# Start-up of the two-block kernel: input and rope loads issued from the scalar engine's queue, an early small activation, and a reordered first pass of rest and square on the vector engine

A Trainium2 kernel in raw Bass, reviewed for correctness before it was run.

## The reference

~~~python
import jax, jax.numpy as jnp
from jax import lax
import numpy as np
D_MODEL = 1024
BATCH = 1
SEQ = 512
DEPTH = 2
HEAD_DIM = 64
ROPE_THETA = 10000.0
EPS = 1e-6
NEG_INF = -1e30
Q_BLOCK = 128
MLA_HEADS = 8
MLA_Q_RANK = 256
MLA_KV_RANK = 128
MLA_NOPE_DIM = 64
MLA_ROPE_DIM = 32
MLA_V_DIM = 64
DIL_PATTERNS = ((128, 1), (512, 4), (2048, 16))
DIL_HEADS_PER_GROUP = 4
DIL_HEADS = DIL_HEADS_PER_GROUP * len(DIL_PATTERNS)
BAND_BLOCK = 128
NA_HEADS = 8
NA_KH = 8
NA_KW = 16
GRID_W = 64
N_BRANCH = 3
D_FF = -(-(8 * D_MODEL) // (3 * 256)) * 256
A_COLS = MLA_Q_RANK + MLA_KV_RANK + MLA_ROPE_DIM
B_COLS = 3 * DIL_HEADS * HEAD_DIM
C_COLS = 3 * NA_HEADS * HEAD_DIM
G_COLS = N_BRANCH * D_MODEL
IN_COLS = A_COLS + B_COLS + C_COLS + G_COLS
IN_SPLITS = (MLA_Q_RANK, MLA_Q_RANK + MLA_KV_RANK, A_COLS, A_COLS + B_COLS, A_COLS + B_COLS + C_COLS)
A_OUT = MLA_HEADS * MLA_V_DIM
B_OUT = DIL_HEADS_PER_GROUP * HEAD_DIM
C_OUT = NA_HEADS * HEAD_DIM
def rms_norm(x, g):
    xf = x.astype(jnp.float32)
    y = xf * lax.rsqrt(jnp.mean(xf * xf, axis=-1, keepdims=True) + EPS)
    return (y * g.astype(jnp.float32)).astype(x.dtype)
def rope_tables(seq_len, dim):
    pos = jnp.arange(seq_len, dtype=jnp.float32)
    inv = jnp.power(ROPE_THETA, -jnp.arange(0, dim, 2, dtype=jnp.float32) / dim)
    ang = pos[:, None] * inv[None, :]
    return jnp.cos(ang), jnp.sin(ang)
def apply_rope(x, cos, sin):
    xf = x.astype(jnp.float32)
    x1, x2 = jnp.split(xf, 2, axis=-1)
    return jnp.concatenate([x1 * cos - x2 * sin, x2 * cos + x1 * sin], axis=-1).astype(x.dtype)
def mla_mixer(c_q, c_kv, k_rope, g_q, g_kv, w_uq, w_ukv):
    B, S = c_q.shape[0], c_q.shape[1]
    q = (rms_norm(c_q, g_q) @ w_uq).reshape(B, S, MLA_HEADS, MLA_NOPE_DIM + MLA_ROPE_DIM)
    kv = (rms_norm(c_kv, g_kv) @ w_ukv).reshape(B, S, MLA_HEADS, MLA_NOPE_DIM + MLA_V_DIM)
    cos, sin = rope_tables(S, MLA_ROPE_DIM)
    q_nope = q[..., :MLA_NOPE_DIM]
    q_rope = apply_rope(q[..., MLA_NOPE_DIM:], cos[:, None], sin[:, None])
    k_nope, v = kv[..., :MLA_NOPE_DIM], kv[..., MLA_NOPE_DIM:]
    k_rope = apply_rope(k_rope, cos, sin)
    scale = (MLA_NOPE_DIM + MLA_ROPE_DIM) ** -0.5
    nb = S // Q_BLOCK
    def to_blocks(t):
        return t.reshape(B, nb, Q_BLOCK, *t.shape[2:]).swapaxes(0, 1)
    def attend(blk):
        qn, qr = blk
        s = (jnp.einsum('bqhd,bkhd->bhqk', qn, k_nope, preferred_element_type=jnp.float32)
             + jnp.einsum('bqhr,bkr->bhqk', qr, k_rope, preferred_element_type=jnp.float32)) * scale
        p = jax.nn.softmax(s, axis=-1).astype(v.dtype)
        return jnp.einsum('bhqk,bkhd->bqhd', p, v)
    o = lax.map(attend, (to_blocks(q_nope), to_blocks(q_rope)))
    return o.swapaxes(0, 1).reshape(B, S, A_OUT)
def banded_attention(q, k, v, radius):
    N, L, H, D = q.shape
    nb = -(-L // BAND_BLOCK)
    Lp = nb * BAND_BLOCK
    kw = BAND_BLOCK + 2 * radius
    qb = jnp.pad(q, ((0, 0), (0, Lp - L), (0, 0), (0, 0))).reshape(N, nb, BAND_BLOCK, H, D)
    pad_k = ((0, 0), (radius, Lp - L + radius), (0, 0), (0, 0))
    idx = jnp.arange(nb)[:, None] * BAND_BLOCK + jnp.arange(kw)[None, :]
    kb = jnp.pad(k, pad_k)[:, idx]
    vb = jnp.pad(v, pad_k)[:, idx]
    s = jnp.einsum('ncqhd,nckhd->nchqk', qb, kb, preferred_element_type=jnp.float32) * (D ** -0.5)
    qpos = jnp.arange(nb)[:, None] * BAND_BLOCK + jnp.arange(BAND_BLOCK)[None, :]
    kpos = (idx - radius)[:, None, :]
    mask = (jnp.abs(qpos[:, :, None] - kpos) <= radius) & (kpos >= 0) & (kpos < L)
    s = jnp.where(mask[None, :, None], s, NEG_INF)
    m = jnp.max(s, axis=-1, keepdims=True)
    e = jnp.exp(s - m)
    den = jnp.sum(e, axis=-1, keepdims=True)
    p = (e / den).astype(v.dtype)
    lse = (m + jnp.log(den))[..., 0]
    o = jnp.einsum('nchqk,nckhd->ncqhd', p, vb).reshape(N, Lp, H, D)[:, :L]
    lse = lse.transpose(0, 1, 3, 2).reshape(N, Lp, H)[:, :L]
    return o, lse
def dilated_mixer(q, k, v):
    B, S = q.shape[0], q.shape[1]
    H, D = DIL_HEADS_PER_GROUP, HEAD_DIM
    outs, lses = [], []
    for g, (window, dilation) in enumerate(DIL_PATTERNS):
        hs = slice(g * H, (g + 1) * H)
        L = S // dilation
        def split(t):
            return t[:, :, hs].reshape(B, L, dilation, H, D).swapaxes(1, 2).reshape(B * dilation, L, H, D)
        o, lse = banded_attention(split(q), split(k), split(v), window // (2 * dilation))
        outs.append(o.reshape(B, dilation, L, H, D).swapaxes(1, 2).reshape(B, S, H, D))
        lses.append(lse.reshape(B, dilation, L, H).swapaxes(1, 2).reshape(B, S, H))
    alpha = jax.nn.softmax(jnp.stack(lses), axis=0).astype(q.dtype)
    o = jnp.einsum('gbsh,gbshd->bshd', alpha, jnp.stack(outs))
    return o.reshape(B, S, B_OUT)
def neighbourhood_mixer(q, k, v, rpb):
    B, S, H, D = q.shape
    rows = S // GRID_W
    kh = min(NA_KH, rows)
    r = jnp.arange(rows)
    c = jnp.arange(GRID_W)
    rs = jnp.clip(r - kh // 2, 0, rows - kh)
    cs = jnp.clip(c - NA_KW // 2, 0, GRID_W - NA_KW)
    key_cols = cs[:, None] + jnp.arange(NA_KW)[None, :]
    dc = key_cols - c[:, None] + (NA_KW - 1)
    scale = D ** -0.5
    def attend_row(inp):
        q_row, r0, r_i = inp
        key_rows = r0 + jnp.arange(kh)
        idx = key_rows[None, :, None] * GRID_W + key_cols[:, None, :]
        kg = k[:, idx].reshape(B, GRID_W, kh * NA_KW, H, D)
        vg = v[:, idx].reshape(B, GRID_W, kh * NA_KW, H, D)
        dr = key_rows - r_i + (NA_KH - 1)
        bias = rpb[:, dr[None, :, None], dc[:, None, :]].reshape(H, GRID_W, kh * NA_KW)
        s = jnp.einsum('bchd,bcnhd->bhcn', q_row, kg, preferred_element_type=jnp.float32) * scale
        s = s + bias.astype(jnp.float32)[None]
        p = jax.nn.softmax(s, axis=-1).astype(v.dtype)
        return jnp.einsum('bhcn,bcnhd->bchd', p, vg)
    q_rows = q.reshape(B, rows, GRID_W, H, D).swapaxes(0, 1)
    o = lax.map(attend_row, (q_rows, rs, r))
    return o.swapaxes(0, 1).reshape(B, S, C_OUT)
def first_inputs(seed: int = 0) -> dict:
    key = jax.random.key(seed)
    ks = jax.random.split(key, 17)
    def normal(k, shape, fan_in):
        return jax.random.normal(k, shape, jnp.float32) * (fan_in ** -0.5)
    def gain(k, shape):
        return 1.0 + 0.01 * jax.random.normal(k, shape, jnp.float32)
    return {
        'x': jax.random.normal(ks[0], (BATCH, SEQ, D_MODEL), jnp.float32),
        'w_in': normal(ks[1], (DEPTH, D_MODEL, IN_COLS), D_MODEL),
        'g_mix': gain(ks[2], (DEPTH, D_MODEL)),
        'g_q': gain(ks[3], (DEPTH, MLA_Q_RANK)),
        'g_kv': gain(ks[4], (DEPTH, MLA_KV_RANK)),
        'w_uq': normal(ks[5], (DEPTH, MLA_Q_RANK, MLA_HEADS * (MLA_NOPE_DIM + MLA_ROPE_DIM)), MLA_Q_RANK),
        'w_ukv': normal(ks[6], (DEPTH, MLA_KV_RANK, MLA_HEADS * (MLA_NOPE_DIM + MLA_V_DIM)), MLA_KV_RANK),
        'rpb': 0.1 * jax.random.normal(ks[7], (DEPTH, NA_HEADS, 2 * NA_KH - 1, 2 * NA_KW - 1), jnp.float32),
        'w_pa': normal(ks[8], (DEPTH, A_OUT, D_MODEL), A_OUT),
        'w_pb': normal(ks[9], (DEPTH, B_OUT, D_MODEL), B_OUT),
        'w_pc': normal(ks[10], (DEPTH, C_OUT, D_MODEL), C_OUT),
        'w_o': normal(ks[11], (DEPTH, D_MODEL, D_MODEL), D_MODEL),
        'g_ffn': gain(ks[12], (DEPTH, D_MODEL)),
        'w1': normal(ks[13], (DEPTH, D_MODEL, D_FF), D_MODEL),
        'w3': normal(ks[14], (DEPTH, D_MODEL, D_FF), D_MODEL),
        'w2': normal(ks[15], (DEPTH, D_FF, D_MODEL), D_FF),
        'g_final': gain(ks[16], (D_MODEL,)),
    }
def first_block(x, w_in, g_mix, g_q, g_kv, w_uq, w_ukv, rpb, w_pa, w_pb, w_pc, w_o, g_ffn, w1, w3, w2, g_final):
    B, S = x.shape[0], x.shape[1]
    cos_b, sin_b = rope_tables(S, HEAD_DIM)
    for l in range(DEPTH):
        h = rms_norm(x, g_mix[l])
        proj = h @ w_in[l]
        c_q, c_kv, k_r, qkv_b, qkv_c, gate_logits = jnp.split(proj, IN_SPLITS, axis=-1)
        y_a = mla_mixer(c_q, c_kv, k_r, g_q[l], g_kv[l], w_uq[l], w_ukv[l])
        qkv_b = qkv_b.reshape(B, S, 3, DIL_HEADS, HEAD_DIM)
        q_b = apply_rope(qkv_b[:, :, 0], cos_b[:, None], sin_b[:, None])
        k_b = apply_rope(qkv_b[:, :, 1], cos_b[:, None], sin_b[:, None])
        y_b = dilated_mixer(q_b, k_b, qkv_b[:, :, 2])
        qkv_c = qkv_c.reshape(B, S, 3, NA_HEADS, HEAD_DIM)
        y_c = neighbourhood_mixer(qkv_c[:, :, 0], qkv_c[:, :, 1], qkv_c[:, :, 2], rpb[l])
        gates = jax.nn.sigmoid(gate_logits.astype(jnp.float32)).astype(x.dtype).reshape(B, S, N_BRANCH, D_MODEL)
        merged = (gates[:, :, 0] * (y_a @ w_pa[l])
                  + gates[:, :, 1] * (y_b @ w_pb[l])
                  + gates[:, :, 2] * (y_c @ w_pc[l]))
        x = x + merged @ w_o[l]
        h = rms_norm(x, g_ffn[l])
        x = x + (jax.nn.silu(h @ w1[l]) * (h @ w3[l])) @ w2[l]
    return rms_norm(x, g_final)
ATTN_W = D_MODEL // 2
N_Q_HEADS = ATTN_W // HEAD_DIM
N_KV_HEADS = N_Q_HEADS // 4
GQA_GROUP = N_Q_HEADS // N_KV_HEADS
KV_W = N_KV_HEADS * HEAD_DIM
CONV_W = D_MODEL // 4
CONV_HEADS = CONV_W // HEAD_DIM
CONV_K = 3
FFT_W = D_MODEL // 4
FFT_GROUP_DIM = 64
FFT_GROUPS = FFT_W // FFT_GROUP_DIM
MIX_W = ATTN_W + CONV_W + FFT_W
IN_SIZES = (ATTN_W, KV_W, KV_W, ATTN_W, CONV_W, CONV_W, CONV_W, CONV_W, FFT_W, FFT_W)
IN_W = sum(IN_SIZES)
ROPE_HALF = HEAD_DIM // 2
RMS_EPS = 1e-6
LN_EPS = 1e-5
DEEPNORM_ALPHA = (2 * DEPTH) ** 0.25
DEEPNORM_BETA = (8 * DEPTH) ** -0.25
ADA_SCALE = 0.1
def _layer_norm(x, eps):
    xf = x.astype(jnp.float32)
    mu = jnp.mean(xf, axis=-1, keepdims=True)
    xc = xf - mu
    var = jnp.mean(xc * xc, axis=-1, keepdims=True)
    return (xc * lax.rsqrt(var + eps)).astype(x.dtype)
def _rms_norm(x, gain):
    xf = x.astype(jnp.float32)
    y = xf * lax.rsqrt(jnp.mean(xf * xf, axis=-1, keepdims=True) + RMS_EPS)
    return (y * gain.astype(jnp.float32)).astype(x.dtype)
def _axial_angles(seq_len):
    rows = seq_len // GRID_W
    row_pos = jnp.repeat(jnp.arange(rows, dtype=jnp.float32), GRID_W)
    col_pos = jnp.tile(jnp.arange(GRID_W, dtype=jnp.float32), rows)
    inv_freq = 1.0 / (ROPE_THETA ** (jnp.arange(0, ROPE_HALF, 2, dtype=jnp.float32) / ROPE_HALF))
    return row_pos[:, None] * inv_freq, col_pos[:, None] * inv_freq
def _rope_half(x, ang):
    cos = jnp.cos(ang)[:, None, :].astype(x.dtype)
    sin = jnp.sin(ang)[:, None, :].astype(x.dtype)
    x1, x2 = jnp.split(x, 2, axis=-1)
    return jnp.concatenate([x1 * cos - x2 * sin, x2 * cos + x1 * sin], axis=-1)
def _axial_rope(x, row_ang, col_ang):
    xr, xc = jnp.split(x, 2, axis=-1)
    return jnp.concatenate([_rope_half(xr, row_ang), _rope_half(xc, col_ang)], axis=-1)
def _attention(q, k, v):
    b, s = q.shape[0], q.shape[1]
    nb = s // Q_BLOCK
    scale = HEAD_DIM ** -0.5
    qg = q.reshape(b, nb, Q_BLOCK, N_KV_HEADS, GQA_GROUP, HEAD_DIM).transpose(1, 0, 2, 3, 4, 5)
    def block(qb):
        scores = jnp.einsum('bqkgd,bskd->bkgqs', qb, k,
                            preferred_element_type=jnp.float32) * scale
        p = jax.nn.softmax(scores, axis=-1).astype(v.dtype)
        return jnp.einsum('bkgqs,bskd->bqkgd', p, v)
    o = lax.map(block, qg)
    return o.transpose(1, 0, 2, 3, 4, 5).reshape(b, s, ATTN_W)
def _short_conv(u, w):
    s = u.shape[1]
    pad = CONV_K // 2
    up = jnp.pad(u, ((0, 0), (pad, pad), (0, 0)))
    return sum(up[:, j:j + s, :] * w[j] for j in range(CONV_K))
def _fourier(u, f_mix):
    b, s = u.shape[0], u.shape[1]
    ug = u.reshape(b, s, FFT_GROUPS, FFT_GROUP_DIM).astype(jnp.float32)
    f = jnp.fft.fft2(ug, axes=(1, 3), norm='ortho').real.astype(u.dtype)
    f = jnp.einsum('bsgc,gcd->bsgd', f, f_mix)
    return f.reshape(b, s, FFT_W)
def _split_indices():
    return np.cumsum(np.array(IN_SIZES))[:-1].tolist()
def second_inputs(seed: int = 0) -> dict:
    key = jax.random.key(seed)
    ks = jax.random.split(key, 12)
    f32 = jnp.float32
    x = jax.random.normal(ks[0], (BATCH, SEQ, D_MODEL), f32)
    c = jax.random.normal(ks[1], (BATCH, D_MODEL), f32)
    w_ada = jax.random.normal(ks[2], (DEPTH, D_MODEL, 3 * D_MODEL), f32) * (D_MODEL ** -0.5) * ADA_SCALE
    b_ada = jax.random.normal(ks[3], (DEPTH, 3 * D_MODEL), f32) * 0.01
    w_in = jax.random.normal(ks[4], (DEPTH, D_MODEL, IN_W), f32) * (D_MODEL ** -0.5)
    q_gain = 1.0 + 0.05 * jax.random.normal(ks[5], (DEPTH, HEAD_DIM), f32)
    k_gain = 1.0 + 0.05 * jax.random.normal(ks[6], (DEPTH, HEAD_DIM), f32)
    conv_w = jax.random.normal(ks[7], (DEPTH, CONV_K, CONV_W), f32) * (CONV_K ** -0.5)
    f_mix = jax.random.normal(ks[8], (DEPTH, FFT_GROUPS, FFT_GROUP_DIM, FFT_GROUP_DIM), f32) * (FFT_GROUP_DIM ** -0.5)
    w_out = jax.random.normal(ks[9], (DEPTH, MIX_W, D_MODEL), f32) * (MIX_W ** -0.5) * DEEPNORM_BETA
    ln_g = 1.0 + 0.05 * jax.random.normal(ks[10], (DEPTH, D_MODEL), f32)
    ln_b = 0.01 * jax.random.normal(ks[11], (DEPTH, D_MODEL), f32)
    return {"x": x, "c": c, "w_ada": w_ada, "b_ada": b_ada, "w_in": w_in,
            "q_gain": q_gain, "k_gain": k_gain, "conv_w": conv_w, "f_mix": f_mix,
            "w_out": w_out, "ln_g": ln_g, "ln_b": ln_b}
def second_block(x, c, w_ada, b_ada, w_in, q_gain, k_gain, conv_w, f_mix, w_out, ln_g, ln_b):
    b, s, _ = x.shape
    row_ang, col_ang = _axial_angles(s)
    split_idx = _split_indices()
    for l in range(DEPTH):
        mod = c @ w_ada[l] + b_ada[l]
        shift, scale, gate = jnp.split(mod, 3, axis=-1)
        h = _layer_norm(x, LN_EPS) * (1.0 + scale[:, None, :]) + shift[:, None, :]
        proj = h @ w_in[l]
        q, k, v, g_a, cu, cb, cc, g_c, fu, g_f = jnp.split(proj, split_idx, axis=-1)
        q = _axial_rope(_rms_norm(q.reshape(b, s, N_Q_HEADS, HEAD_DIM), q_gain[l]), row_ang, col_ang)
        k = _axial_rope(_rms_norm(k.reshape(b, s, N_KV_HEADS, HEAD_DIM), k_gain[l]), row_ang, col_ang)
        v = v.reshape(b, s, N_KV_HEADS, HEAD_DIM)
        y_attn = _attention(q, k, v) * jax.nn.silu(g_a)
        y_conv = cb * _short_conv(cc * cu, conv_w[l]) * jax.nn.silu(g_c)
        y_four = _fourier(fu, f_mix[l]) * jax.nn.silu(g_f)
        y = jnp.concatenate([y_attn, y_conv, y_four], axis=-1) @ w_out[l]
        x = _layer_norm(DEEPNORM_ALPHA * x + (1.0 + gate[:, None, :]) * y, LN_EPS) * ln_g[l] + ln_b[l]
    return x
def setup_inputs(seed=0):
    out = dict(first_inputs(seed))
    for name, value in second_inputs(seed + 1).items():
        if name != "x":
            out[name + "_2"] = value
    return out
def reference(
    x, w_in, g_mix, g_q, g_kv, w_uq, w_ukv, rpb, w_pa, w_pb, w_pc, w_o, g_ffn, w1, w3, w2,
    g_final, c_2, w_ada_2, b_ada_2, w_in_2, q_gain_2, k_gain_2, conv_w_2, f_mix_2, w_out_2,
    ln_g_2, ln_b_2,
):
    x = first_block(
        x, w_in, g_mix, g_q, g_kv, w_uq, w_ukv, rpb, w_pa, w_pb, w_pc, w_o, g_ffn, w1, w3, w2,
        g_final,
    )
    return second_block(
        x, c_2, w_ada_2, b_ada_2, w_in_2, q_gain_2, k_gain_2, conv_w_2, f_mix_2, w_out_2,
        ln_g_2, ln_b_2,
    )
_drawn_inputs = setup_inputs
def setup_inputs(seed=0):
    import zlib
    import numpy as np
    out = dict(_drawn_inputs(seed))
    spreads = {}
    factors = {'g_mix': 8.0,
     'g_q': 8.0,
     'g_kv': 8.0,
     'rpb': 4.804,
     'g_ffn': 5.306,
     'g_final': 5.468,
     'b_ada_2': 8.0,
     'q_gain_2': 8.0,
     'k_gain_2': 8.0,
     'ln_b_2': 3.899}
    for name, (base, spread) in spreads.items():
        noise = np.random.default_rng([zlib.crc32(name.encode()), seed]).standard_normal(out[name].shape)
        drawn = base * np.exp(spread * noise) if base else spread * noise
        out[name] = __import__('jax').numpy.asarray(drawn.astype(out[name].dtype))
    for name, factor in factors.items():
        out[name] = (out[name] * factor).astype(out[name].dtype)
    return out
~~~

## The kernel before

This version passed the check below.

Parts that the change does not touch are left out, as marked.

~~~python
from contextlib import ExitStack, contextmanager
import numpy as np
import concourse.bass as bass
from concourse import mybir
F32 = mybir.dt.float32
F32R = mybir.dt.float32r
ALU = mybir.AluOpType
ACT = mybir.ActivationFunctionType
AX_X = mybir.AxisListType.X
P = 128
T = 512
D = 1024
DC = D // P
DEPTH = 2
NQB = T // P
HALF_T = T // 2 + 2
HD = 64
EPS = 1e-6
LN_EPS = 1e-5
NEG = -1e30
THETA = 10000.0
GRID = 64
ROWS = T // GRID
UNIT = DC * P
Q_RANK, KV_RANK, A_HEADS, NOPE, ROPE = 256, 128, 8, 64, 32
A_SCALE = (NOPE + ROPE) ** -0.5
HD_SCALE = HD ** -0.5
B_HEADS = 4
B_TILES = 3 * B_HEADS * HD // P
C_HEADS = 8
C_TILES = C_HEADS * HD // P
C_WIN = 256
C_START = [0, 64, 192, 256]
C_BIAS = [0, 1, 1, 2]
C_VSTART = [0, 64, 128, 192, 256, 320, 384]
RADIUS = 64
D_FF = 2816
FF_TILES = D_FF // P
FF_PARTS = [8, 8, 6]
A_COLS = Q_RANK + KV_RANK + ROPE
B_COL = A_COLS
C_COL = B_COL + 3 * 12 * HD
G_COL = C_COL + 3 * C_HEADS * HD
HALF = UNIT // 2
Y_A, Y_B, Y_C = (0, 14), (4, 18), (6, 10)
B_Q, B_K, B_KREST = 0, 12, (16, 10, 17, 11)
ALPHA = (2 * DEPTH) ** 0.25
IN2_UNITS = 22
ADA_UNITS = 24
# ... lines 50 to 73 left out
def build(nc, d):
    ctx = ExitStack()
    with ctx:
# ... lines 77 to 86 left out
        TILE = 4 * T
# ... lines 88 to 128 left out
        places = [y_at + i * TILE for i in range(16, 20)] + [hd + i * TILE for i in (18, 19, 8, 9, 10, 11, 12)]
        q_parts = [at(f"q_parts{i}", [P, T], o, F32R) for i, o in enumerate(places[0:8])]
        k_lead = [at(f"k_lead{i}", [P, T], o, F32R) for i, o in enumerate(places[8:10])]
        prob = own("prob", [P, 2, 768])
        pt = own("pt", [P, 2, 768])
# ... lines 134 to 138 left out
        tmp = [pt[:].rearrange("p a b -> p (a b)")[:, i * T:(i + 1) * T] for i in range(3)]
        rope = own("rope", [P, 2, T])
        tab_at = room(2 * TILE)
        tab_a = at("tab_a", [P, 2, T], tab_at)
# ... lines 143 to 149 left out
        ones, headsel = cst[:, 2 * P:2 * P + 1], cst[:, 2 * P + 2:2 * P + 4]
        v1_all = own("v1_all", [P, DEPTH + 1, N_V1])
        v1 = own("v1", [P, N_V1])
        gnext = own("gnext", [P, DC])
# ... lines 154 to 167 left out
        rden = own("rden", [P, 8])
        one = own("one", [P, 1])
        dummy = own("dummy", [P, 16])
        otok = own("otok", [P, T])
        ps = [ctx.enter_context(nc.psum_tensor(f"ps{b}", [P, T], F32)) for b in range(8)]
        def sem(name):
            return ctx.enter_context(nc.semaphore(name))
# ... lines 175 to 246 left out
        y2_done = sem("y2_done")
        in_x = [sem(f"in_x{i}") for i in range(DC // 2)]
        in_cst, in_tab, in_fmix = sem("in_cst"), sem("in_tab"), sem("in_fmix")
        rope_in, in_rope = sem("rope_in"), sem("in_rope")
        out_done = sem("out_done")
        dve_step = sem("dve_step")
# ... lines 253 to 258 left out
                    src.rearrange("p f (c r) -> p f c r", r=ROWS))
        K_PAIRS = A_HEADS // 2
        KV_STEPS = K_PAIRS + NQB
        UNITS_1 = (77, 76)
        X_COLS = 2 * NQB + len(C_VSTART)
        AT_PHASE, AT_COL, AT_C = NQB, 2 * NQB, 16
        sqa = [ada_acc[:, 0, 0:T], ada_acc[:, 0, T:2 * T], ada_acc[:, 1, 0:T]]
        N_CST, N_TAB = 2, 5
        block = ctx.enter_context(nc.Block())
        @block.sync
        def _(sp):
            split_n = [Count(), Count()]
            ud_n, ada_n = [Count(1), Count(1)], [Count(), Count()]
            ln_n, kv_n, rope_n = Count(), Count(), Count()
            def load(s, src, cols=UNIT, wait=True):
                if wait:
                    sp.wait_ge(split[s], split_n[s].next())
                to = raw[:, s, :]
                if cols < UNIT:
                    to = to.rearrange("p (h c) -> p h c", h=2)[:, :, 0:cols // 2]
                    src = src.rearrange("p (h c) -> p h c", h=2)
                sp.dma_start(to, src).then_inc(landed[s], 16)
            def load_ada(s, src):
                sp.wait_ge(ada_used[s], ada_n[s].next())
                sp.dma_start(raw[:, s, :], src).then_inc(landed[s], 16)
            for t, name in ((v1_all, "v1"), (cst, "cst")):
                sp.dma_start(t[:], d[name]).then_inc(in_cst, 16)
            for i, sm in enumerate(in_x):
                r = slice(2 * i, 2 * i + 2)
                sp.dma_start(x[:, r], d["xT"][:, r]).then_inc(sm, 16)
            sp.dma_start(rope[:], d["rope_b"]).then_inc(in_rope, 16)
            with repeat(sp, DEPTH, [(split_n[0], UNITS_1[0]), (split_n[1], UNITS_1[1]), (rope_n, 3),
                                    (kv_n, KV_STEPS), (ada_n[0], 12), (ada_n[1], 12)]) as lay:
                def abc(first, pairs):
                    with repeat(sp, pairs, [(split_n[0], 1), (split_n[1], 1)]) as j:
                        for s in range(2):
                            load(s, d["w_abc"][lay, 2 * j + (first + s)])
                abc(0, 11)
                for s in range(2):
                    load(s, d["w_a"][lay, s])
                sp.wait_ge(c_ready, rope_n.next(3))
                sp.dma_start(rope[:], d["rope_b"]).then_inc(in_rope, 16)
                for s in range(2):
                    load(s, d["w_ada"][lay, s])
                with repeat(sp, DC // 2 - 1, [(ada_n[0], 1), (ada_n[1], 1)]) as j:
                    for s in range(2):
                        load_ada(s, d["w_ada"][lay, 2 * j + (2 + s)])
                load_ada(0, d["w_a"][lay, 2])
                load(0, d["w_ada"][lay, DC])
                load_ada(1, d["w_ada"][lay, DC + 1])
                with repeat(sp, DC - 1, [(ada_n[0], 1), (ada_n[1], 1)]) as j:
                    for s in range(2):
                        load_ada(s, d["w_ada"][lay, 2 * j + (DC + 2 + s)])
                for s in range(2):
                    load_ada(s, d["w_abc"][lay, 22 + s])
                sp.wait_ge(kv_got, kv_n.next(KV_STEPS))
                sp.dma_start(bias_c[:], d["bias_c"][lay]).then_inc(bias_in, 16)
                abc(24, 5)
# ... lines 317 to 326 left out
                with repeat(sp, DC // 2, [(split_n[0], 1), (split_n[1], 1)]) as j:
                    for s in range(2):
                        load(s, d["w_o"][lay, 2 * j + s])
                for part, n in enumerate(FF_PARTS):
                    with repeat(sp, n, [(split_n[0], 1), (split_n[1], 1)]) as j:
                        for s in range(2):
                            load(s, d["w13"][lay, j + 8 * part, s])
                    with repeat(sp, DC // 2, [(split_n[0], 1), (split_n[1], 1)]) as j:
                        for s in range(2):
                            load(s, d["w2_%d" % part][lay, 2 * j + s], n * P)
            sp.wait_ge(in_rope, 16 * (DEPTH + 1))
            sp.dma_start(rope[:], d["rope_2"]).then_inc(rope_in, 16)
            sp.dma_start(chdft[:], d["chdft"]).then_inc(rope_in, 16)
            for s in range(2):
# ... lines 341 to 364 left out
        def _(pool):
# ... lines 366 to 368 left out
            def cut(s, cols=UNIT):
                pool.wait_ge(landed[s], land_n[s].next(16))
                n = done_n[s].next()
                for first, free, made in ((0, half_used[s], half_split[s]), (HALF, unit_done[s], split[s])):
                    r = slice(first, first + cols // 2)
                    pool.wait_ge(free, n)
                    pool.tensor_tensor(whi[:, s, r], raw[:, s, r], one[:, 0:1].to_broadcast([P, cols // 2]),
                                       ALU.mult).then_inc(hi_made, 1)
                    pool.wait_ge(hi_made, hi_n.next())
# ... lines 378 to 404 left out
            with repeat(pool, DEPTH, [(land_n[0], (UNITS_1[0] + 12) * 16), (land_n[1], (UNITS_1[1] + 12) * 16),
# ... lines 406 to 424 left out
                pairs(DC // 2)
                for part, n in enumerate(FF_PARTS):
                    pairs(n)
                    pairs(DC // 2, n * P)
# ... lines 429 to 439 left out
        def _(pe):
# ... lines 441 to 447 left out
            qn_n, qs_n, chu_n, dft_n, fou_n, y2_n, ex_n = Count(), Count(), Count(), Count(), Count(), Count(), Count()
            def tiles(bank, s, n, moving, rest, m=P, half=None, each=None):
                out = ps[bank][0:m, :]
                per = n // 2 if half is None else n
                for c in range(n):
                    part, k = (c // per, c % per) if half is None else (half, c)
                    w = slice(part * HALF + k * m, part * HALF + (k + 1) * m)
                    if each:
                        pe.wait_ge(*each(c))
                    if k == 0:
                        pe.wait_ge((half_split, split)[part][s], split_n[s].now())
                    nc.tensor.matmul(out, whi[:, s, w], moving[:, c, :], start=(c == 0), stop=False)
                    nc.tensor.matmul(out, whi[:, s, w], rest[:, c, :], start=False, stop=False)
                    last = nc.tensor.matmul(out, wlo[:, s, w], moving[:, c, :], start=False, stop=(c == n - 1))
                    if half is None and c == per - 1:
                        last.then_inc(half_used[s], 1)
                return last
            def unit(s, n, moving, rest, m=P, each=None):
                pe.wait_ge(bank_free[s], free_n[s].next())
                split_n[s].next()
                tiles(s, s, n, moving, rest, m, each=each).then_inc(unit_done[s], 1)
            def pairs(times, n, moving, rest, each=None):
                if each:
                    unit(0, n, moving, rest, each=each)
                    unit(1, n, moving, rest)
                with repeat(pe, times - 1 if each else times,
                            [(split_n[0], 1), (split_n[1], 1), (free_n[0], 1), (free_n[1], 1)]):
                    for s in range(2):
                        unit(s, n, moving, rest)
            def chunk_by_chunk(sm, count, n):
                first = count.now() - n + 1
                return lambda c: (sm, first + c)
# ... lines 480 to 552 left out
            with repeat(pe, DEPTH, [(split_n[0], UNITS_1[0]), (split_n[1], UNITS_1[1]), (free_n[0], 55), (free_n[1], 55),
# ... lines 554 to 761 left out
                h_n.next(DC)
                for part, n in enumerate(FF_PARTS):
                    if part == 0:
                        unit(0, DC, h_hi, h_lo, each=chunk_by_chunk(h_ready, h_n, DC))
# ... lines 766 to 780 left out
            def layer_norm(parts):
                for i, (part, wait) in enumerate(parts):
                    pe.wait_ge(*wait)
                    sums = nc.tensor.matmul(ps[5][:], ones.to_broadcast([P, P]), part, start=(i == 0),
# ... lines 785 to 790 left out
            with repeat(pe, DEPTH, [(split_n[0], 15), (split_n[1], 15), (free_n[0], 15), (free_n[1], 15),
# ... lines 792 to 857 left out
                def g_scores(qb, hh, bank):
                    group, block_of_q = hh // 4, slice(qb * P, (qb + 1) * P)
                    q = q_parts[2 * (hh % 4) + group]
                    nc.tensor.matmul(ps[bank][:], q[:, block_of_q], k_lead[group][:], start=True, stop=False)
# ... lines 862 to 883 left out
        def _(act):
# ... lines 885 to 894 left out
            def root(cols, first=0):
                act.wait_ge(var_ready, var_n.next())
                nc.scalar.activation(std[:, first:first + cols], var[:, first:first + cols], ACT.Sqrt).then_inc(std_ready, 1)
            def gained(c, gain):
                nc.scalar.activation(h[:, c, :], x[:, c, :], ACT.Copy, scale=gain[:, c:c + 1]).then_inc(hhi_ready, 1)
                nc.scalar.activation(s32[:, c, :], x[:, c, :], ACT.Square).then_inc(sq_ready, 1)
            def next_input(gain):
                for c in range(DC):
                    act.wait_ge(bank_free[c % 2], free_n[c % 2].next())
                    gained(c, gain)
            def attention(n_heads, cols, src, move_pt, y_out, ring, gated=False, between=None):
                n = NQB * n_heads
# ... lines 907 to 909 left out
                    act.wait_ge(nm_ready, nm_n.next())
                    qb, hh = i // n_heads, i % n_heads
                    nc.scalar.activation(ring[i % len(ring)], src(i), ACT.Exp, bias=negmax[:, i % 4:i % 4 + 1],
                                         scale=1.0, accum_out=den[:, qb % 2, hh:hh + 1]).then_inc(p_ready, 1)
                for i in range(n + 3):
                    if i == 0:
                        for k in range(ahead):
                            expo(k)
                        if between:
                            between()
                    if i < n and move_pt:
                        act.wait_ge(t_done, t_n.next())
                        first = (6, 0)[i % 2] if chunks <= 4 else 6
                        if chunks > 4:
                            nc.scalar.activation(pt[:, i % 2, 4 * P:cols], ps[0][:, 0:cols - 4 * P], ACT.Copy)
                        nc.scalar.activation(pt[:, i % 2, 0:min(chunks, 4) * P], ps[first][:, 0:min(chunks, 4) * P],
                                             ACT.Copy).then_inc(pt_ready, 1)
                    if i + ahead < n:
                        expo(i + ahead)
                    if i >= 2 and (i - 2) % n_heads == 0 and i > 2:
                        qb = (i - 2) // n_heads - 1
                        dst, srcy = y_out(qb, 0)
                        if gated:
                            act.wait_ge(yg_ready, yg_n.next())
                        else:
                            act.wait_ge(yt_done, yt_n.next())
                        nc.scalar.activation(dst, srcy, ACT.Copy).then_inc(yhi_ready, 1)
            act.wait_ge(in_cst, 16 * N_CST)
            for c in range(DC):
                act.wait_ge(in_x[c // 2], 16)
                gained(c, v1_all[:, 0, :])
            for t, name in ((tab_a, "tab_a"), (mask_b, "mask_b"), (cvec, "cvec"),
                            (gfin, "gfin"), (v2_all, "v2")):
                act.dma_start(t[:], d[name]).then_inc(in_tab, 16)
            with repeat(act, DEPTH, [(ud_n[0], UNITS_1[0]), (ud_n[1], UNITS_1[1]), (free_n[0], 55), (free_n[1], 55), (var_n, 3),
                                     (sum_n, 2), (fin_n, 22), (proj_n, 8), (c_n, 3), (kv_n, KV_STEPS - 1), (nm_n, 80),
                                     (t_n, 80), (yt_n, 12), (gl_n, 3 * DC), (m_n, DC), (ff_n, FF_TILES)]):
                def rope_tiles(scale, times):
                    with repeat(act, times, [(ud_n[0], 1), (ud_n[1], 1), (fin_n, 2)]):
                        for s in range(2):
                            act.wait_ge(fin_done, fin_n.next())
                            act.wait_ge(unit_done[s], ud_n[s].next())
                            nc.scalar.activation(prob[:, s, 0:T], ps[s][:], ACT.Copy, scale=scale)
                            for half in range(4):
                                to, frm = 32 * half, 32 * (half ^ 1)
                                last = nc.scalar.activation(tmp[s][to:to + 32, :], ps[s][frm:frm + 32, :], ACT.Copy,
                                                            scale=scale)
                            last.then_inc(bank_free[s], 1)
                def v_tiles(times, order):
                    with repeat(act, times, [(ud_n[0], 1), (ud_n[1], 1), (fin_n, 2)]):
                        for s in range(2):
                            act.wait_ge(fin_done, fin_n.next())
                            dst, src = order(tmp[s], ps[s][:])
                            copy_out(s, dst, src)
                act.wait_ge(sum_ready, sum_n.next())
# ... lines 965 to 972 left out
                def lead(src, to, halves):
                    for hh in range(B_HEADS):
                        r = slice(HD * (hh % 2), HD * (hh % 2) + HD)
                        for other in range(halves):
                            half = (hh + other) % 2
# ... lines 978 to 984 left out
                for u in range(3):
                    act.wait_ge(unit_done[u % 2], ud_n[u % 2].next())
                    nc.scalar.activation(c3[:, u, :], ps[u % 2][:], ACT.Copy)
                    nc.scalar.activation(sqa[u], ps[u % 2][:], ACT.Square).then_inc(bank_free[u % 2], 1)
                ud_n[1].next()
                root(2 * NQB, AT_C)
                def y_block(at, n, order):
                    def out(qb, rest):
                        return order(qb, y[:, at[rest]:at[rest] + n, :],
                                     ps[(7, 1)[qb % 2]][:, 0:n * P].rearrange("p (f q) -> p f q", q=P))
                    return out
# ... lines 996 to 1048 left out
                root(NQB)
                for part, n in enumerate(FF_PARTS):
                    with repeat(act, n, [(ud_n[0], 1), (ud_n[1], 1), (free_n[0], 1), (free_n[1], 1), (ff_n, 1)]) as j:
                        ud_n[0].next()
# ... lines 1053 to 1065 left out
            def layer_norm(emit):
                for c in range(DC):
                    act.wait_ge(hn_ready, hn_n.next())
                    nc.scalar.activation(lnsq[:, c, :], s32[:, c, :], ACT.Square).then_inc(sq_ready, 1)
                root(NQB)
                for c in range(DC):
                    act.wait_ge(hn_ready, hn_n.next())
                    emit(c)
            with repeat(act, DEPTH, [(ud_n[0], 15), (ud_n[1], 15), (var_n, 3), (hn_n, 4 * DC),
# ... lines 1075 to 1082 left out
                with repeat(act, 2, [(ud_n[0], 1), (ud_n[1], 1)]) as j:
                    for s in range(2):
                        act.wait_ge(unit_done[s], ud_n[s].next())
                        nc.scalar.activation(qk2[:, bass.ds(2 * j + s, 1), :].rearrange("p a t -> p (a t)"), ps[s][:], ACT.Copy)
                        nc.scalar.activation(sqt[:, bass.ds(2 * j + s, 1), :].rearrange("p a t -> p (a t)"), ps[s][:],
                                             ACT.Square).then_inc(bank_free[s], 1)
                act.wait_ge(unit_done[0], ud_n[0].next())
                nc.scalar.activation(qk2[:, 4, :], ps[0][:], ACT.Copy)
                nc.scalar.activation(sqt[:, 4, :], ps[0][:], ACT.Square).then_inc(bank_free[0], 1)
                copy_out(1, prob[:, 0, 0:T], ps[1][:])
                root(40)
# ... lines 1094 to 1098 left out
                def lead(t):
                    act.wait_ge(fin_done, fin_n.next() + 2)
                    for g in range(2):
                        r = slice(HD * g, HD * g + HD)
                        if t < 4:
                            last = nc.scalar.activation(q_parts[2 * t + g][r, :], qk2[r, t, :], ACT.Copy)
# ... lines 1105 to 1118 left out
                def last_gate():
                    gate(7)
                    for i in range(8):
                        t, blk = i // 4, i % 4
                        act.wait_ge(ch_done, ch_n.next())
                        nc.scalar.activation(ac[:, blk, t].rearrange("p k c -> p (k c)"), ps[5 + 2 * (i % 2)][:, 0:2 * P],
                                             ACT.Copy).then_inc(ch_used, 1)
                def g_out(qb, rest):
                    return (y[:, 8 * rest:8 * rest + 4, qb * P:(qb + 1) * P],
                            ytmp[:].rearrange("p (f q) -> p f q", q=P))
                attention(8, T, lambda i: ps[2 + i % 3][:], False, g_out, ring_3, gated=True,
# ... lines 1130 to 1142 left out
        def _(dve):
# ... lines 1144 to 1150 left out
            sig_n, mhi_n, mg_n, pr_n, ir_n, si_n = Count(), Count(), Count(), Count(3), Count(), Count()
            qb_n, odd_n, mix_n, y2hi_n, qhi_n, bl_n = Count(), Count(), Count(), Count(), Count(), Count()
            def step(instruction):
                instruction.then_inc(dve_step, 1)
                dve.wait_ge(dve_step, st_n.next())
            def roots(cols, first=0, signal=True):
                r = slice(first, first + cols)
                dve.wait_ge(std_ready, std_n.next())
                step(nc.vector.reciprocal(rs[:, r], std[:, r]))
                step(nc.vector.tensor_tensor(nt[:, r], rs[:, r], rs[:, r], ALU.mult))
                step(nc.vector.scalar_tensor_tensor(out=nt[:, r], in0=nt[:, r], scalar=-0.5,
                                                    in1=var[:, r], op0=ALU.mult, op1=ALU.mult))
                last = nc.vector.scalar_tensor_tensor(out=rs[:, r], in0=nt[:, r], scalar=1.5, in1=rs[:, r],
                                                      op0=ALU.add, op1=ALU.mult)
                last.then_inc(rs_ready, 1) if signal else step(last)
            def variance(bank, cols, first, width, eps):
                return nc.vector.tensor_scalar(var[:, first:first + cols], ps[bank][:, 0:cols], 1.0 / width, eps,
                                               ALU.mult, ALU.add)
            def x_norm(cols):
                dve.wait_ge(nsum_done, nsum_n.next())
                variance(6, cols, 0, D, EPS).then_inc(var_ready, 1)
                roots(cols)
            def token_scale(bank):
                dve.wait_ge(rsb_done, rsb_n.next())
                nc.vector.tensor_copy(rsb[:], ps[bank][:]).then_inc(rsb_ready, 1)
                dve.wait_ge(rsb_ready, rb_n.next())
                nc.vector.memset(dummy[:, 13:14], 0.0)
            def rest_and_square(c, gain):
                dve.wait_ge(hhi_ready, hhi_n.next())
                nc.vector.scalar_tensor_tensor(out=h[:, DC + c, :], in0=x[:, c, :], scalar=gain[:, c:c + 1],
                                               in1=h[:, c, :].bitcast(F32), op0=ALU.mult, op1=ALU.subtract).then_inc(h_ready, 1)
                dve.wait_ge(sq_ready, sq_n.next())
                if c > 0:
                    added = nc.vector.tensor_tensor(s32[:, 0, :], s32[:, 0, :], s32[:, c, :], ALU.add)
                    added.then_inc(sum_ready, 1) if c == DC - 1 else step(added)
            def add_x(first, m):
                chunk = x[:, bass.ds(m, 1), :].rearrange("p a t -> p (a t)")
                dve.wait_ge(unit_done[first], ud_n[first].next())
                nc.vector.tensor_tensor(chunk, ps[first][:], chunk, ALU.add).then_inc(bank_free[first], 1)
                free_n[first].next()
            def attention(n_heads, cols, maximum, move_pt, y_out, ring, gated=False, between=None):
                n = NQB * n_heads
                ob = (7, 1)
                def smax(i):
                    dve.wait_ge(s_done, s_n.next())
                    src = maximum(i // n_heads, i % n_heads, i)
                    nc.vector.tensor_reduce(negmax[:, i % 4:i % 4 + 1], src, AX_X, ALU.max,
                                            negate=True).then_inc(nm_ready, 1)
                for i in range(n + 4):
                    if i == 0:
                        for k in range(len(ring)):
                            smax(k)
                        if between:
                            between()
                    if i < n and move_pt:
                        dve.wait_ge(t_done, t_n.next())
                        nc.vector.tensor_copy(pt[:, i % 2, 0:cols], ps[(6, 0)[i % 2]][:, 0:cols]).then_inc(pt_ready, 1)
                    if i + len(ring) < n:
                        smax(i + len(ring))
                    if i > 0 and i % n_heads == 0 and i <= n:
                        qb = i // n_heads - 1
                        dve.wait_ge(o_done, o_n.next())
                        step(nc.vector.reciprocal(rden[:, 0:n_heads], den[:, qb % 2, 0:n_heads]))
                        nc.vector.tensor_tensor(
                            otok[:, 0:n_heads * HD].rearrange("p (h e) -> p h e", e=HD),
                            ps[ob[qb % 2]][:, 0:n_heads * HD].rearrange("p (h e) -> p h e", e=HD),
                            rden[:, 0:n_heads].unsqueeze(2).to_broadcast([P, n_heads, HD]),
                            ALU.mult).then_inc(on_ready, 1)
                    if gated and i > 2 and (i - 2) % n_heads == 0:
                        qb = (i - 2) // n_heads - 1
                        dve.wait_ge(yt_done, yt_n.next())
                        nc.vector.tensor_tensor(ytmp[:].rearrange("p (f q) -> p f q", q=P),
                                                ps[ob[qb % 2]][:].rearrange("p (f q) -> p f q", q=P),
                                                sg[:, 0:4, qb * P:(qb + 1) * P], ALU.mult).then_inc(yg_ready, 1)
                    if i > 3 and (i - 3) % n_heads == 0:
                        qb = (i - 3) // n_heads - 1
                        dve.wait_ge(yhi_ready, yhi_n.next())
                        hi_, src = y_out(qb, 0)
                        lo_, _ = y_out(qb, 1)
                        nc.vector.tensor_tensor(lo_, src, hi_.bitcast(F32), ALU.subtract).then_inc(y_ready, 1)
            nc.vector.memset(one[:], 1.0).then_inc(dve_step, 1)
            for i, (sm, v) in enumerate([(split[0], 1), (split[1], 1), (unit_done[0], 1), (unit_done[1], 1),
                                         (half_split[0], 1), (half_split[1], 1), (half_used[0], 1), (half_used[1], 1),
                                         (bank_free[0], 1), (bank_free[1], 1), (fin_done, 2), (gl_ready, 3),
                                         (pr_used, 3)]):
                nc.vector.memset(dummy[:, i:i + 1], 0.0).then_inc(sm, v)
            dve.wait_ge(in_cst, 16 * N_CST)
            for c in range(DC):
                dve.wait_ge(in_x[c // 2], 16)
                rest_and_square(c, v1_all[:, 0, :])
            with repeat(dve, DEPTH, [(st_n, STEPS_1), (ud_n[0], UNITS_1[0]), (ud_n[1], UNITS_1[1]), (free_n[0], 55), (free_n[1], 55),
                                     (nsum_n, 3), (std_n, 3), (rsb_n, 4), (hhi_n, 2 * DC), (post_n, 10), (rb_n, 3), (ir_n, 16),
                                     (proj_n, 8), (ch_n, 3), (bl_n, 2), (s_n, 80), (t_n, 80), (o_n, 12), (yhi_n, 12), (bias_n, 16),
                                     (adone_n, 1), (sq_n, 2 * DC), (sig_n, 3 * DC), (pr_n, 3 * DC), (si_n, FF_TILES), (mhi_n, DC + FF_TILES), (mg_n, DC + FF_TILES)]) as lay:
                step(nc.vector.tensor_copy(v1[:], v1_all[:, bass.ds(lay, 1), :].rearrange("p a v -> p (a v)")))
                step(nc.vector.tensor_copy(gnext[:], v1_all[:, bass.ds(lay + 1, 1), 0:DC].rearrange("p a v -> p (a v)")))
                x_norm(X_COLS)
                token_scale(7)
                dve.wait_ge(in_rope, ir_n.next(16))
                for i in range(2):
                    step(nc.vector.tensor_tensor(rope[:, i, :], rope[:, i, :], rsb[:], ALU.mult))
                nc.vector.memset(dummy[:, 13:14], 0.0)
                def b_rope(dst, first, times):
                    with repeat(dve, times, [(free_n[0], 1), (free_n[1], 1), (st_n, 2)]) as j:
                        for s in range(2):
                            dve.wait_ge(bank_free[s], free_n[s].next())
                            t = prob[:, s, 0:T]
                            nc.vector.tensor_tensor(tmp[s], tmp[s], rope[:, 1, :], ALU.mult)
                            step(nc.vector.tensor_tensor(t, t, rope[:, 0, :], ALU.mult))
                            to = dst[:, bass.ds(2 * j + (first + s), 1), :].rearrange("p a (f i) -> p (a i) f", f=4)
                            nc.vector.tensor_tensor(to, t.rearrange("p (i f) -> p i f", f=4),
                                                    tmp[s].rearrange("p (i f) -> p i f", f=4),
                                                    ALU.add).then_inc(fin_done, 1)
                def b_rest(src, lead, to):
                    dve.wait_ge(blead_ready, bl_n.next())
                    for hh in range(B_HEADS):
                        r = slice(HD * (hh % 2), HD * (hh % 2) + HD)
                        place, half = to(hh)
                        last = nc.vector.tensor_tensor(y[HD * half:HD * half + HD, place, :], src[r, hh // 2, :],
# ... lines 1270 to 1303 left out
                dve.wait_ge(rsb_done, rsb_n.next())
                for i, (g, bank) in enumerate(((16, 6), (17, 6), (18, 7))):
                    nc.vector.scalar_tensor_tensor(out=c3[:, i, :], in0=c3[:, i, :], scalar=v1[:, g:g + 1],
                                                   in1=ps[bank][:], op0=ALU.mult, op1=ALU.mult).then_inc(c_ready, 1)
# ... lines 1308 to 1327 left out
                def y_block(at, n, order):
                    def out(qb, rest):
                        return order(qb, y[:, at[rest]:at[rest] + n, :],
                                     ps[(7, 1)[qb % 2]][:, 0:n * P].rearrange("p (f q) -> p f q", q=P))
                    return out
# ... lines 1333 to 1336 left out
                nc.vector.tensor_copy(ka_[64:96, :, :], krt[64:96, :].unsqueeze(1).to_broadcast([32, A_HEADS, T]))
                for four, banks in enumerate(((0, 2), (5, 6))):
                    dve.wait_ge(proj_done, proj_n.now() + 4 * four + 2)
                    straight, turned = ps[banks[0]], tmp[four]
                    nc.vector.tensor_tensor(turned, ps[banks[1]][:], tab_a[:, 1, :], ALU.mult)
                    step(nc.vector.tensor_tensor(straight[:], straight[:], tab_a[:, 0, :], ALU.mult))
                    for e in range(4):
                        r = slice(32 * e, 32 * e + 32)
                        last = nc.vector.tensor_tensor(qa_[64:96, 4 * four + e, :], straight[r, :], turned[r, :], ALU.add)
                    last.then_inc(turns_read, 1)
# ... lines 1347 to 1367 left out
                def c_keys(first, units):
                    for t in range(2):
                        dve.wait_ge(unit_done[t], ud_n[t].next(units))
                        for half in range(2):
                            r = slice(HD * half, HD * half + HD)
                            to, frm = by_column(kc_[r, 2 * (first + t) + half, :], ps[t][r, :])
                            _, by = by_column(kc_[r, 2 * (first + t) + half, :], rsb[r, :])
# ... lines 1375 to 1387 left out
                with repeat(dve, DC // 2, [(ud_n[0], 5), (ud_n[1], 5), (sig_n, 6), (pr_n, 6), (mhi_n, 2), (st_n, 2)]) as j:
                    for e in range(2):
# ... lines 1390 to 1406 left out
                        nc.vector.tensor_tensor(mg[:, bass.ds(2 * j + (DC + e), 1), :].rearrange("p a t -> p (a t)"), t1,
                                                mg[:, bass.ds(2 * j + e, 1), :].rearrange("p a t -> p (a t)").bitcast(F32),
                                                ALU.subtract).then_inc(mg_ready, 1)
                def residual_and_input(gain):
                    for m in range(DC):
                        add_x(m % 2, m)
                        if m >= 1:
                            rest_and_square(m - 1, gain)
                    rest_and_square(DC - 1, gain)
                def residual():
# ... lines 1417 to 1450 left out
            def sum_up(src, ready, count):
# ... lines 1452 to 1456 left out
                nc.vector.tensor_tensor(acc, acc, src[:, DC - 1, :], ALU.add).then_inc(sum_ready, 1)
            def layer_norm(gain, shift=None):
                dve.wait_ge(rsb_done, rsb_n.next())
                for c in range(DC):
# ... lines 1461 to 1476 left out
            with repeat(dve, DEPTH, [(st_n, STEPS_2), (ud_n[0], 15), (ud_n[1], 15), (nsum_n, 3), (std_n, 3), (rsb_n, 4),
# ... lines 1478 to 1540 left out
                for t in range(2):
                    put_y(t, conv_out[t])
                    free_n[t].next(15)
                def g_out(qb, rest):
                    return (y[:, 8 * rest:8 * rest + 4, qb * P:(qb + 1) * P],
                            ytmp[:].rearrange("p (f q) -> p f q", q=P))
# ... lines 1547 to 1572 left out
def tables():
# ... lines 1574 to 1580 left out
    rope_b = np.stack([np.tile(np.concatenate([c, c]), (2, 1)), np.tile(np.concatenate([-s, s]), (2, 1))], 1)
    c, s = angles(ROPE)
    cc, ss = np.concatenate([c, c]), np.concatenate([-s, s])
    tab_a = np.stack([np.tile(cc, (4, 1)), np.tile(ss, (4, 1))], 1)
# ... lines 1585 to 1587 left out
    for p in (np.repeat(np.arange(ROWS), GRID), np.tile(np.arange(GRID), ROWS)):
        a = (p.astype(f)[:, None] * inv).astype(f)
        parts.append((np.cos(a).T.astype(f), np.sin(a).T.astype(f)))
    rope_2 = np.stack([np.tile(np.concatenate([c for c, _ in parts for _ in range(2)]), (2, 1)),
                       np.tile(np.concatenate([q for _, s in parts for q in (-s, s)]), (2, 1))], 1)
# ... lines 1593 to 1622 left out
def kernel(**inputs):
# ... lines 1624 to 1666 left out
    two = [np.tile(a[k], (1, 2)).T[:, :, None] for k in ("q_gain_2", "k_gain_2")]
    arrays = dict(
# ... lines 1669 to 1678 left out
        v1=np.concatenate([np.concatenate([column(a[k]) for k in ("g_mix", "g_ffn", "g_q", "g_kv")], -1),
                           np.tile(column(a["g_final"])[:, None], (1, 1, 3))[:, :, 0:N_V1]], 1),
# ... lines 1681 to 1686 left out
    dram = {k: nc.dram_tensor(k, v.shape, mybir.dt.from_np(v.dtype), kind="ExternalInput").ap() for k, v in arrays.items()}
    dram["out"] = nc.dram_tensor("out", (P, DC, T), F32, kind="ExternalOutput").ap()
# ... lines 1689 to 1692 left out
~~~

## The change

The change shortens the start of the kernel. The loads of `x` and the first rope table move from the sync queue to the scalar engine's queue, so the sync engine can go straight from the constants to the weight units. A one-column Square is placed ahead of the first real work so that the activation table is loaded while the inputs are still in flight. On the vector engine `rest_and_square` is split, so the first pass produces the `h` remainders that the matmuls need before it spends time on the sum of squares.

~~~diff
--- before.py
+++ after.py
@@ -282,12 +282,8 @@
                 sp.wait_ge(ada_used[s], ada_n[s].next())
                 sp.dma_start(raw[:, s, :], src).then_inc(landed[s], 16)
             for t, name in ((v1_all, "v1"), (cst, "cst")):
                 sp.dma_start(t[:], d[name]).then_inc(in_cst, 16)
-            for i, sm in enumerate(in_x):
-                r = slice(2 * i, 2 * i + 2)
-                sp.dma_start(x[:, r], d["xT"][:, r]).then_inc(sm, 16)
-            sp.dma_start(rope[:], d["rope_b"]).then_inc(in_rope, 16)
             with repeat(sp, DEPTH, [(split_n[0], UNITS_1[0]), (split_n[1], UNITS_1[1]), (rope_n, 3),
                                     (kv_n, KV_STEPS), (ada_n[0], 12), (ada_n[1], 12)]) as lay:
                 def abc(first, pairs):
                     with repeat(sp, pairs, [(split_n[0], 1), (split_n[1], 1)]) as j:
@@ -933,8 +929,13 @@
                             act.wait_ge(yg_ready, yg_n.next())
                         else:
                             act.wait_ge(yt_done, yt_n.next())
                         nc.scalar.activation(dst, srcy, ACT.Copy).then_inc(yhi_ready, 1)
+            for i, sm in enumerate(in_x):
+                r = slice(2 * i, 2 * i + 2)
+                act.dma_start(x[:, r], d["xT"][:, r]).then_inc(sm, 16)
+            act.dma_start(rope[:], d["rope_b"]).then_inc(in_rope, 16)
+            nc.scalar.activation(dummy[:, 14:15], one[:, 0:1], ACT.Square)
             act.wait_ge(in_cst, 16 * N_CST)
             for c in range(DC):
                 act.wait_ge(in_x[c // 2], 16)
                 gained(c, v1_all[:, 0, :])
@@ -1174,16 +1175,20 @@
                 dve.wait_ge(rsb_done, rsb_n.next())
                 nc.vector.tensor_copy(rsb[:], ps[bank][:]).then_inc(rsb_ready, 1)
                 dve.wait_ge(rsb_ready, rb_n.next())
                 nc.vector.memset(dummy[:, 13:14], 0.0)
-            def rest_and_square(c, gain):
+            def rest(c, gain):
                 dve.wait_ge(hhi_ready, hhi_n.next())
                 nc.vector.scalar_tensor_tensor(out=h[:, DC + c, :], in0=x[:, c, :], scalar=gain[:, c:c + 1],
                                                in1=h[:, c, :].bitcast(F32), op0=ALU.mult, op1=ALU.subtract).then_inc(h_ready, 1)
+            def square(c):
                 dve.wait_ge(sq_ready, sq_n.next())
                 if c > 0:
                     added = nc.vector.tensor_tensor(s32[:, 0, :], s32[:, 0, :], s32[:, c, :], ALU.add)
                     added.then_inc(sum_ready, 1) if c == DC - 1 else step(added)
+            def rest_and_square(c, gain):
+                rest(c, gain)
+                square(c)
             def add_x(first, m):
                 chunk = x[:, bass.ds(m, 1), :].rearrange("p a t -> p (a t)")
                 dve.wait_ge(unit_done[first], ud_n[first].next())
                 nc.vector.tensor_tensor(chunk, ps[first][:], chunk, ALU.add).then_inc(bank_free[first], 1)
@@ -1236,9 +1241,13 @@
                 nc.vector.memset(dummy[:, i:i + 1], 0.0).then_inc(sm, v)
             dve.wait_ge(in_cst, 16 * N_CST)
             for c in range(DC):
                 dve.wait_ge(in_x[c // 2], 16)
-                rest_and_square(c, v1_all[:, 0, :])
+                rest(c, v1_all[:, 0, :])
+                if c > 3:
+                    square(c - 4)
+            for c in range(4, DC):
+                square(c)
             with repeat(dve, DEPTH, [(st_n, STEPS_1), (ud_n[0], UNITS_1[0]), (ud_n[1], UNITS_1[1]), (free_n[0], 55), (free_n[1], 55),
                                      (nsum_n, 3), (std_n, 3), (rsb_n, 4), (hhi_n, 2 * DC), (post_n, 10), (rb_n, 3), (ir_n, 16),
                                      (proj_n, 8), (ch_n, 3), (bl_n, 2), (s_n, 80), (t_n, 80), (o_n, 12), (yhi_n, 12), (bias_n, 16),
                                      (adone_n, 1), (sq_n, 2 * DC), (sig_n, 3 * DC), (pr_n, 3 * DC), (si_n, FF_TILES), (mhi_n, DC + FF_TILES), (mg_n, DC + FF_TILES)]) as lay:
~~~

## The check

The check is the build for the chip, then a run in the instruction-level simulator with its race detector on. The run must end, and the outputs must be finite and agree with the reference within bounds. The ways it can end:

A. it passes
B. a data race: two accesses to the same memory (SBUF, PSUM or DRAM) that nothing orders, a PSUM bank conflict among them
C. a semaphore race: a wait that different increments can meet, or an increment or clear that is not ordered with a wait and can change what the wait sees
D. deadlock or hang: instructions wait on each other for ever, whether the build finds the cycle, the simulator stops, or the run times out
E. NaN or inf turns up in an output or on the way
F. wrong values: finite, but they differ from the reference by more than the check allows
G. a read of memory that was never written or still holds another tile's data, or an access out of bounds
H. the build refuses the kernel: no space, an operand or instruction that the hardware rules do not allow, or a check of the builder such as low-precision accumulation
I. the chip stops the program with an error

## The review, before the run

**The early activation (least trust).** ACT now runs `nc.scalar.activation(dummy[:, 14:15], one[:, 0:1], ACT.Square)`.
- Its input `one` is written inside the same block by another engine: `nc.vector.memset(one[:], 1.0).then_inc(dve_step, 1)`.
- The new ACT code before the read is five `act.dma_start` calls. None of them waits on anything.
- The first wait shown on ACT, `act.wait_ge(in_cst, 16 * N_CST)`, comes after the activation. It concerns the SP loads of `v1_all` and `cst`, not DVE.
- `dve_step` reaches 1 when the memset is done, but no `act.wait_ge(dve_step, 1)` is visible.
- The Trainium skill's architecture overview says the engines run their own streams and meet only through semaphores. Five DMA issues make it likely in time that the memset has landed, but they order nothing.
- Pool also reads `one`, in `cut`. There `pool.wait_ge(free, n)` needs at least the initial increments of `half_used` and `unit_done`, which DVE posts after the memset. ACT has no such chain.
- The only rescue would be a wait in the left-out head of the ACT function. That head did not change, and the start-up code shown before the change had no need of `one`.
- The value does not matter, since the result goes to a scratch column. A race detector judges the accesses, not the use of the value.
- If ACT came first, the read would hit never-written memory. With five issues ahead of it and a one-column memset first on DVE, that is less likely.

**`dummy[:, 14:15]`.** The initial loop has 13 entries, columns 0 to 12, and `token_scale` uses column 13. Column 14 is free in the visible code.

**`in_x`.** Each of the four semaphores gets 16 from one DMA. ACT and DVE both wait `in_x[c // 2]` for 16 before reading chunk `c`. Safe.

**`rope` and `in_rope`.**
- The first increment now comes from ACT's queue and the later ones from SP's.
- DVE waits `in_rope` through `ir_n.next(16)`, scales `rope`, and later increments `c_ready` three times.
- SP reloads only after `sp.wait_ge(c_ready, rope_n.next(3))`. The second 16 therefore cannot fill the first wait, and the overwrite is ordered.
- The total before `rope_2` is still 16 × (DEPTH + 1) = 48. Safe.

**`in_cst`.** Two SP loads give 32, and `16 * N_CST` is 32. ACT still waits before `gained` reads `v1_all`, and DVE before `rest`. Safe.

**Split of `rest_and_square`.**
- `rest` runs for c = 0 to 7. `square` runs for 0 to 3 inside the loop, at c = 4 to 7, then for 4 to 7 after it.
- That is eight `hhi_n.next()` and eight `sq_n.next()`, each in the original order.
- `square` steps for c = 1 to 6 and posts `sum_ready` at c = 7, so there are still six `dve_step` increments and one `sum_ready`.
- `h_ready` still rises eight times, in chunk order.
- `s32[:, 0, :]` is changed only after ACT's Square of that chunk, and each add waits for the previous one through `step`. The sum order is the same, so the numerics are too.
- Later callers use the wrapper, which keeps the old sequence.

**Deadlock.** ACT's initial `gained` loop does not wait on DVE, so delaying `square` cannot block it. The DMA issues on ACT wait for nothing. SP loses only unconditional DMAs.

**Build.** Plain fp32 copies may be issued from ACT, which already issues the `in_tab` loads. The activation takes one [128, 1] input and output, and Square is used elsewhere in the same form.

The moved loads and the reordered vector pass hold. The unsynchronised read of `one` does not.

Chances: A 0.10, B 0.79, C 0.02, D 0.01, E 0.02, F 0.01, G 0.04, H 0.01, I 0.00.

Forecast: B.

## The result

The version failed with a data race.

~~~text
RaceCondition: Single-core race (core 0)
READ(one_125) without proper synchronization with prior op WRITE(one_125) which is DVE instruction #1, but this READ is only synchronized with DVE instructions through #0.
Prior Instruction I-8699 : DVE Memset out=[dt.float32@one_125_set:[[1, 128], [1, 1]]] mode=Const constant=1065353216  update:S[dve_step]++1
Current Instruction I-7117 : ACT Activation out=[dt.float32@dummy_126_set+14:[[16, 128], [1, 1]]] in=[dt.float32@one_125_set:[[1, 128], [1, 1]], 0, 1, 0] func=ActivationFunctionType.Square 
~~~

## The repair

A later version passed the same check. Against the failing version:

~~~diff
--- before.py
+++ after.py
@@ -928,18 +928,19 @@
                         if gated:
                             act.wait_ge(yg_ready, yg_n.next())
                         else:
                             act.wait_ge(yt_done, yt_n.next())
                         nc.scalar.activation(dst, srcy, ACT.Copy).then_inc(yhi_ready, 1)
             for i, sm in enumerate(in_x):
                 r = slice(2 * i, 2 * i + 2)
                 act.dma_start(x[:, r], d["xT"][:, r]).then_inc(sm, 16)
             act.dma_start(rope[:], d["rope_b"]).then_inc(in_rope, 16)
+            act.wait_ge(dve_step, 1)
             nc.scalar.activation(dummy[:, 14:15], one[:, 0:1], ACT.Square)
             act.wait_ge(in_cst, 16 * N_CST)
             for c in range(DC):
                 act.wait_ge(in_x[c // 2], 16)
                 gained(c, v1_all[:, 0, :])
             for t, name in ((tab_a, "tab_a"), (mask_b, "mask_b"), (cvec, "cvec"),
                             (gfin, "gfin"), (v2_all, "v2")):
                 act.dma_start(t[:], d[name]).then_inc(in_tab, 16)
             with repeat(act, DEPTH, [(ud_n[0], UNITS_1[0]), (ud_n[1], UNITS_1[1]), (free_n[0], 55), (free_n[1], 55), (var_n, 3),
~~~

## Why

**The fault.** The change puts a new instruction on the scalar engine:

`nc.scalar.activation(dummy[:, 14:15], one[:, 0:1], ACT.Square)`

Its input `one` is written on the vector engine by the first instruction shown in that stream:

`nc.vector.memset(one[:], 1.0).then_inc(dve_step, 1)`

Both sit inside the same block, on different engines. In the start-up code shown, the only ACT instructions before the activation are five `act.dma_start` calls: four for `x` and one for `rope`. None of them has a wait. The first wait in that code, `act.wait_ge(in_cst, 16 * N_CST)`, comes after the activation. Moreover it counts the SP loads of `v1_all` and `cst`, so it would say nothing about DVE even if it came first.

**How the message arises.** The memset is DVE instruction #1, and it is the one that posts `update:S[dve_step]++1`. The activation has received no semaphore value that DVE posts, so it is "only synchronized with DVE instructions through #0". The write #1 lies outside what ACT knows, and the detector stops at the read.

The report calls the memset the "Prior Instruction". In that run, then, the write was dealt with before the read. The complaint is that no semaphore ordered the two, and not that a bad value was seen.

**The repair.** One line is added between the DMA issues and the activation:

`act.wait_ge(dve_step, 1)`

In the code shown, the value 1 can come only from the memset:

- The next increments of `dve_step` in code order are made by `step(added)` in `square`, first at chunk 1.
- That call must first pass `dve.wait_ge(sq_ready, sq_n.next())`.
- `sq_ready` is posted by ACT in `gained`, which follows the new wait in ACT's own stream.

So no other shown increment can meet the wait. It also closes no cycle, because the memset waits for nothing shown.

This is a cure and not a silencing. The increment is attached to the memset itself, so the wait gives the read a real order after the write. It stands after the five DMA issues, so the loads of `x` and `rope` are not held back by it.

**What has nothing to do with it.** The repair touches none of the following, and the repaired version passed the same check with all of them in place:

- the move of the `x` and `rope` loads from SP to ACT;
- the split into `rest` and `square`;
- the delayed squares in the first DVE pass;
- the use of `dummy` column 14.

Pool also reads `one`, in `cut`. There `pool.wait_ge(free, n)` precedes the read, and DVE posts the initial values of `half_used` and `unit_done` after the memset. The version before the change passed with that read.

**Not settled.** The runs give no times, so they do not show whether the early activation shortens the start, nor how close the read came to the write.

## On a chip

Harm to the output is unlikely: if ACT read `one` too early it would square stale bytes into `dummy[:, 14:15]`, a column that no shown line reads. This rests on the code shown. The missing order itself would be real there, since the Trainium skill's "The Big Picture" page has the engines run in parallel and synchronize only through semaphores.

## The review in hindsight

The review named the cause and the letter. The deciding step was to ask who writes the input of the new activation and then list the new ACT instructions before it: "None of them waits on anything." It did not let timing stand in for order. It noted that five DMA issues make it likely that the memset has landed, "but they order nothing". The tool's report bears this out, since it lists the memset as the prior instruction and still objects.

It also compared Pool, another reader of `one`, and found there the chain through `half_used` and `unit_done` that ACT lacked. It named the missing `act.wait_ge(dve_step, 1)`, which is the line the repair adds. Its clearing of the moved loads and the split first pass agrees with the repaired run. No real flaw stands out.

## What to carry to other kernels

When an instruction is added or moved to the head of an engine's stream, list its operands, find the engine that writes each, and look for a wait in front of it on a value that this writer posts only once that write is complete. Constants set by another engine at start-up need to be ordered before their reader as much as any other data, even for a warm-up instruction whose result is thrown away. DMA issues without waits in between, or a write that happens to land first, give no order. Before waiting on a shared step counter, check that no other increment can reach the value first.
